# MoE overflow-block table: computed along the free axis on VectorE in place of the per-partition rows and the TensorE broadcast

A Trainium2 kernel in raw Bass, reviewed for correctness before it was run.

## The reference

~~~python
import jax, jax.numpy as jnp
from jax import lax
import numpy as np
D_MODEL = 1024
BATCH = 1
SEQ = 256
DEPTH = 1
DEC_BATCH = 8
DEC_SEQ = 8
PAST_LEN = 2048
PAGE_SIZE = 128
N_META = 16
D_MIX = D_MODEL
C_A = D_MIX // 2
HEAD_A = 64
H_A = C_A // HEAD_A
C_B = D_MIX - C_A
CONV_W = 31
D_DECAY_LORA = 64
D_AAA_LORA = 64
D_GATE_LORA = 128
SHIFT_COLS = 3 * C_A + D_DECAY_LORA + D_AAA_LORA + D_GATE_LORA
IN_COLS = SHIFT_COLS + 2 * C_B
N_EXPERTS = 32
TOP_K = 4
D_FF = D_MODEL
SWIGLU_LIMIT = 7.0
SWIGLU_ALPHA = 1.702
MOE_BLOCK = 128
RMS_EPS = 1e-5
LN_EPS = 1e-5
GN_EPS = 64e-5
kernel_name = "rwkv7_conformer_conv_moe_hybrid_step"
def rms_norm(x, g):
    xf = x.astype(jnp.float32)
    return xf * lax.rsqrt(jnp.mean(xf * xf, axis=-1, keepdims=True) + RMS_EPS) * g.astype(jnp.float32)
def layer_norm(x, w, b):
    mu = jnp.mean(x, axis=-1, keepdims=True)
    var = jnp.mean(jnp.square(x - mu), axis=-1, keepdims=True)
    return (x - mu) * lax.rsqrt(var + LN_EPS) * w.astype(jnp.float32) + b.astype(jnp.float32)
def heads(a):
    return a.reshape(*a.shape[:-1], H_A, HEAD_A)
def wkv7_scan(s0, r, decay, k, v, kk, kka):
    def step(s, inp):
        r_t, w_t, k_t, v_t, kk_t, b_t = inp
        sa = jnp.einsum('bhvk,bhk->bhv', s, kk_t)
        s = s * w_t[:, :, None, :] - sa[..., None] * b_t[:, :, None, :] + v_t[..., None] * k_t[:, :, None, :]
        y = jnp.einsum('bhvk,bhk->bhv', s, r_t)
        return s, y
    xs = tuple(jnp.moveaxis(a, 1, 0) for a in (r, decay, k, v, kk, kka))
    s, ys = lax.scan(step, s0.astype(jnp.float32), xs)
    return jnp.moveaxis(ys, 0, 1), s
def rwkv7_mix(p_a, prev_row, wkv0, tshift_mu, decay_w0, decay_w2, iclr_a0, iclr_a2, gate_g2,
              k_k, k_a, r_k, lnx_w, lnx_b):
    p_prev = jnp.concatenate([prev_row[:, None, :].astype(p_a.dtype), p_a[:, :-1]], axis=1)
    xs = p_a + (p_prev - p_a) * tshift_mu
    r, k, v, w_lo, a_lo, g_lo = jnp.split(
        xs, [C_A, 2 * C_A, 3 * C_A, 3 * C_A + D_DECAY_LORA, 3 * C_A + D_DECAY_LORA + D_AAA_LORA], axis=-1)
    w = -jax.nn.softplus(-(decay_w0 + jnp.tanh(w_lo) @ decay_w2)) - 0.5
    decay = jnp.exp(-jnp.exp(w))
    a = jax.nn.sigmoid(iclr_a0 + a_lo @ iclr_a2)
    g = jax.nn.sigmoid(g_lo) @ gate_g2
    kk = heads(k * k_k)
    kk = kk / jnp.maximum(jnp.sqrt(jnp.sum(kk * kk, axis=-1, keepdims=True)), 1e-12)
    k = k * (1.0 + (a - 1.0) * k_a)
    rh, kh, vh, ah = heads(r), heads(k), heads(v), heads(a)
    y, s_new = wkv7_scan(wkv0, rh, heads(decay), kh, vh, kk, kk * ah)
    mu = jnp.mean(y, axis=-1, keepdims=True)
    var = jnp.mean(jnp.square(y - mu), axis=-1, keepdims=True)
    y = ((y - mu) * lax.rsqrt(var + GN_EPS)).reshape(*y.shape[:-2], C_A) * lnx_w + lnx_b
    bonus = jnp.sum(rh * kh * r_k, axis=-1, keepdims=True) * vh
    y = (y + bonus.reshape(*bonus.shape[:-2], C_A)) * g
    return y, s_new, p_a[:, -1]
def conv_mix(p_b, buf, glu_b, dw_weight, dw_bias, conv_ln_w, conv_ln_b):
    u = p_b + glu_b
    u = u[..., :C_B] * jax.nn.sigmoid(u[..., C_B:])
    ext = jnp.concatenate([buf.astype(u.dtype), u], axis=1)
    z = lax.conv_general_dilated(ext, dw_weight.astype(ext.dtype)[:, None, :], window_strides=(1,),
                                 padding='VALID', dimension_numbers=('NWC', 'WIO', 'NWC'),
                                 feature_group_count=C_B) + dw_bias
    z = layer_norm(z, conv_ln_w, conv_ln_b)
    z = z * jax.nn.sigmoid(z)
    return z, ext[:, -(CONV_W - 1):]
def moe_ffn(h, w_router, b_router, w_gate, b_gate, w_up, b_up, w_down, b_down):
    n = h.shape[0]
    logits = (h @ w_router + b_router).astype(jnp.float32)
    top_val, top_idx = lax.top_k(logits, TOP_K)
    gates = jax.nn.softmax(top_val, axis=-1)
    n_assign = n * TOP_K
    flat_e = top_idx.reshape(-1)
    order = jnp.argsort(flat_e)
    sorted_e = flat_e[order]
    counts = jnp.bincount(flat_e, length=N_EXPERTS)
    padded = (counts + MOE_BLOCK - 1) // MOE_BLOCK * MOE_BLOCK
    pad_end = jnp.cumsum(padded)
    pad_start = pad_end - padded
    start = jnp.cumsum(counts) - counts
    dest = pad_start[sorted_e] + jnp.arange(n_assign) - start[sorted_e]
    n_blocks = (n_assign + N_EXPERTS * (MOE_BLOCK - 1) + MOE_BLOCK - 1) // MOE_BLOCK
    tok = order // TOP_K
    row_token = jnp.full((n_blocks * MOE_BLOCK,), n, jnp.int32).at[dest].set(tok.astype(jnp.int32))
    block_expert = jnp.minimum(jnp.searchsorted(pad_end, jnp.arange(n_blocks) * MOE_BLOCK, side='right'),
                               N_EXPERTS - 1)
    h_pad = jnp.concatenate([h, jnp.zeros((1, h.shape[1]), h.dtype)], axis=0)
    xb = h_pad[row_token].reshape(n_blocks, MOE_BLOCK, h.shape[1])
    def expert_block(args):
        xe, e = args
        gt = jnp.minimum(xe @ w_gate[e] + b_gate[e], SWIGLU_LIMIT)
        up = jnp.clip(xe @ w_up[e] + b_up[e], -SWIGLU_LIMIT, SWIGLU_LIMIT)
        return ((up + 1.0) * gt * jax.nn.sigmoid(SWIGLU_ALPHA * gt)) @ w_down[e] + b_down[e]
    yb = lax.map(expert_block, (xb, block_expert)).reshape(n_blocks * MOE_BLOCK, -1)
    contrib = yb[dest] * gates.reshape(-1)[order][:, None]
    return jax.ops.segment_sum(contrib, tok, num_segments=n)
def layer(x, prev_row, wkv0, conv_buf, norm_mix, w_in, tshift_mu, decay_w0, decay_w2, iclr_a0, iclr_a2,
          gate_g2, k_k, k_a, r_k, lnx_w, lnx_b, glu_b, dw_weight, dw_bias, conv_ln_w, conv_ln_b, w_out,
          norm_ffn, w_router, b_router, w_gate, b_gate, w_up, b_up, w_down, b_down):
    h = rms_norm(x, norm_mix)
    p = h @ w_in
    y_a, wkv_new, row_new = rwkv7_mix(p[..., :SHIFT_COLS], prev_row, wkv0, tshift_mu, decay_w0, decay_w2,
                                      iclr_a0, iclr_a2, gate_g2, k_k, k_a, r_k, lnx_w, lnx_b)
    y_b, buf_new = conv_mix(p[..., SHIFT_COLS:], conv_buf, glu_b, dw_weight, dw_bias, conv_ln_w, conv_ln_b)
    x = x + jnp.concatenate([y_a, y_b], axis=-1) @ w_out
    h2 = rms_norm(x, norm_ffn)
    b, t, d = h2.shape
    x = x + moe_ffn(h2.reshape(b * t, d), w_router, b_router, w_gate, b_gate, w_up, b_up,
                    w_down, b_down).reshape(b, t, d)
    return x, wkv_new, row_new, buf_new
def setup_inputs(seed: int = 0) -> dict:
    key = jax.random.key(seed)
    ks = jax.random.split(key, 40)
    L = DEPTH
    def nrm(k, shape, s):
        return jax.random.normal(k, shape, jnp.float32) * s
    return {
        "x_prompt": nrm(ks[0], (BATCH, SEQ, D_MODEL), 1.0),
        "x_sample": nrm(ks[1], (DEC_BATCH, DEC_SEQ, D_MODEL), 1.0),
        "state_wkv": nrm(ks[2], (L, DEC_BATCH, H_A, HEAD_A, HEAD_A), 0.3),
        "state_shift": nrm(ks[3], (L, DEC_BATCH, SHIFT_COLS), 1.0),
        "state_conv": nrm(ks[4], (L, DEC_BATCH, CONV_W - 1, C_B), 0.5),
        "meta_tokens": nrm(ks[5], (N_META, D_MODEL), 1.0),
        "norm_mix": 1.0 + nrm(ks[6], (L, D_MODEL), 0.02),
        "w_in": nrm(ks[7], (L, D_MODEL, IN_COLS), D_MODEL ** -0.5),
        "tshift_mu": jax.random.uniform(ks[8], (L, SHIFT_COLS), jnp.float32),
        "decay_w0": jax.random.uniform(ks[9], (L, C_A), jnp.float32, minval=-5.0, maxval=0.0),
        "decay_w2": nrm(ks[10], (L, D_DECAY_LORA, C_A), 0.1),
        "iclr_a0": nrm(ks[11], (L, C_A), 0.1),
        "iclr_a2": nrm(ks[12], (L, D_AAA_LORA, C_A), D_AAA_LORA ** -0.5),
        "gate_g2": nrm(ks[13], (L, D_GATE_LORA, C_A), D_GATE_LORA ** -0.5),
        "k_k": 0.85 + nrm(ks[14], (L, C_A), 0.02),
        "k_a": 1.0 + nrm(ks[15], (L, C_A), 0.02),
        "r_k": nrm(ks[16], (L, H_A, HEAD_A), 0.1),
        "lnx_w": 1.0 + nrm(ks[17], (L, C_A), 0.02),
        "lnx_b": nrm(ks[18], (L, C_A), 0.01),
        "glu_b": nrm(ks[19], (L, 2 * C_B), 0.02),
        "dw_weight": nrm(ks[20], (L, CONV_W, C_B), CONV_W ** -0.5),
        "dw_bias": nrm(ks[21], (L, C_B), 0.02),
        "conv_ln_w": 1.0 + nrm(ks[22], (L, C_B), 0.02),
        "conv_ln_b": nrm(ks[23], (L, C_B), 0.01),
        "w_out": nrm(ks[24], (L, D_MIX, D_MODEL), D_MIX ** -0.5),
        "norm_ffn": 1.0 + nrm(ks[25], (L, D_MODEL), 0.02),
        "w_router": nrm(ks[26], (L, D_MODEL, N_EXPERTS), D_MODEL ** -0.5),
        "b_router": nrm(ks[27], (L, N_EXPERTS), 0.01),
        "w_gate": nrm(ks[28], (L, N_EXPERTS, D_MODEL, D_FF), D_MODEL ** -0.5),
        "b_gate": nrm(ks[29], (L, N_EXPERTS, D_FF), 0.02),
        "w_up": nrm(ks[30], (L, N_EXPERTS, D_MODEL, D_FF), D_MODEL ** -0.5),
        "b_up": nrm(ks[31], (L, N_EXPERTS, D_FF), 0.02),
        "w_down": nrm(ks[32], (L, N_EXPERTS, D_FF, D_MODEL), D_FF ** -0.5),
        "b_down": nrm(ks[33], (L, N_EXPERTS, D_MODEL), 0.02),
        "norm_final": 1.0 + nrm(ks[34], (D_MODEL,), 0.02),
    }
def reference(x_prompt, x_sample, state_wkv, state_shift, state_conv, meta_tokens, norm_mix, w_in,
              tshift_mu, decay_w0, decay_w2, iclr_a0, iclr_a2, gate_g2, k_k, k_a, r_k, lnx_w, lnx_b,
              glu_b, dw_weight, dw_bias, conv_ln_w, conv_ln_b, w_out, norm_ffn, w_router, b_router,
              w_gate, b_gate, w_up, b_up, w_down, b_down, norm_final):
    b_p = x_prompt.shape[0]
    meta = jnp.broadcast_to(meta_tokens.astype(x_prompt.dtype)[None], (b_p, N_META, D_MODEL))
    xp = jnp.concatenate([meta, x_prompt], axis=1)
    xs = x_sample
    zero_row = jnp.zeros((b_p, SHIFT_COLS), jnp.float32)
    zero_wkv = jnp.zeros((b_p, H_A, HEAD_A, HEAD_A), jnp.float32)
    zero_buf = jnp.zeros((b_p, CONV_W - 1, C_B), jnp.float32)
    wkv_p, shift_p, conv_p, wkv_s, shift_s, conv_s = [], [], [], [], [], []
    for l in range(DEPTH):
        lw = tuple(a[l] for a in (norm_mix, w_in, tshift_mu, decay_w0, decay_w2, iclr_a0, iclr_a2, gate_g2,
                                  k_k, k_a, r_k, lnx_w, lnx_b, glu_b, dw_weight, dw_bias, conv_ln_w,
                                  conv_ln_b, w_out, norm_ffn, w_router, b_router, w_gate, b_gate, w_up,
                                  b_up, w_down, b_down))
        xp, sw, sr, sc = layer(xp, zero_row, zero_wkv, zero_buf, *lw)
        wkv_p.append(sw); shift_p.append(sr); conv_p.append(sc)
        xs, sw, sr, sc = layer(xs, state_shift[l], state_wkv[l], state_conv[l], *lw)
        wkv_s.append(sw); shift_s.append(sr); conv_s.append(sc)
    y_prompt = rms_norm(xp, norm_final)[:, N_META:].astype(x_prompt.dtype)
    y_sample = rms_norm(xs, norm_final).astype(x_sample.dtype)
    return (y_prompt, y_sample, jnp.stack(wkv_p), jnp.stack(shift_p), jnp.stack(conv_p),
            jnp.stack(wkv_s), jnp.stack(shift_s), jnp.stack(conv_s))
_drawn_inputs = setup_inputs
def setup_inputs(seed=0):
    import zlib
    import numpy as np
    out = dict(_drawn_inputs(seed))
    spreads = {}
    factors = {'lnx_w': 3.252,
     'b_gate': 7.01,
     'b_up': 8.0,
     'b_down': 6.601,
     'norm_final': 8.09,
     'lnx_b': 3.953,
     'conv_ln_b': 3.904}
    for name, (base, spread) in spreads.items():
        noise = np.random.default_rng([zlib.crc32(name.encode()), seed]).standard_normal(out[name].shape)
        drawn = base * np.exp(spread * noise) if base else spread * noise
        out[name] = __import__('jax').numpy.asarray(drawn.astype(out[name].dtype))
    for name, factor in factors.items():
        out[name] = (out[name] * factor).astype(out[name].dtype)
    return out
~~~

## The kernel before

This version passed the check below.

Parts that the change does not touch are left out, as marked.

~~~python
from contextlib import ExitStack
import concourse.bass as bass
from concourse import mybir
ALU = mybir.AluOpType
ACT = mybir.ActivationFunctionType
AX = mybir.AxisListType
F32 = mybir.dt.float32
BF16 = mybir.dt.bfloat16
I32 = mybir.dt.int32
U32 = mybir.dt.uint32
P = 128
DM = 1024
KC = DM // P
META, SEQ = 16, 256
NPR = META + SEQ
NSEQ, SL = 8, 8
NSA = NSEQ * SL
NT = NPR + NSA
TILES = [(0, 128), (128, 128), (256, NT - 256)]
CA, CB = 512, 512
NH, HD = 8, 64
NPAIR = NH // 2
NBA = 14
SHC = NBA * P
CW = 31
HIST = CW - 1
NE, TOPK = 32, 4
LIMIT, ALPHA = 7.0, 1.702
RMS_EPS, LN_EPS, GN_EPS = 1e-5, 1e-5, 64e-5
HALF_DECAY = 0.6065306597126334
UNIT = 2048
RING = 8
UNITS_IN = 11
UNITS_OUT = 4
UPRE = UNITS_IN + UNITS_OUT
UPAIR = 24
C = 64
NOVER = 20
NBLK = NE + NOVER + 2
PAIRS, OPAIRS = NE // 2, NOVER // 2
OUT_ORDER = [2, 3, 0, 1]
IN_ORDER = [7, 9, 8, 10, 6, 2, 3, 0, 1, 4, 5]
CHUNKS = [0, 64, 128, 192, 256, NPR]
LEVELS = [6, 6, 6, 6, 4, 3]
EXTP = HIST + NPR
EXTS = HIST + SL
def build(nc, a):
    ctx = ExitStack()
    with ctx:
        stage_sems = []
        def sem(name):
            return ctx.enter_context(nc.semaphore(name))
        def lsem(name):
            stage_sems.append(nc.alloc_semaphore(name))
# ... lines 55 to 59 left out
        bank = ctx.enter_context(nc.psum_tensor("bank", [P, 8, 512], F32))
        ring = ctx.enter_context(nc.sbuf_tensor("ring", [P, RING, UNIT], F32))
        arena_words = 36800
        arena = ctx.enter_context(nc.sbuf_tensor("arena", [P, arena_words], F32))
# ... lines 64 to 70 left out
        def take(*shape, dt=F32):
# ... lines 72 to 80 left out
            return shaped(v, *shape)
        def b3(ap, n):
            return ap.unsqueeze(2).broadcast_to([ap.shape[0], ap.shape[1], n])
        def b2(ap, n):
            return ap.unsqueeze(1).broadcast_to([ap.shape[0], n, ap.shape[1]])
        ident = take(P)
# ... lines 87 to 111 left out
        ZBD = take(NPAIR, P)
# ... lines 113 to 118 left out
        NVEC = 70
# ... lines 120 to 238 left out
        with nc.Block() as block:
# ... lines 240 to 278 left out
            def _(pool):
                nc.gpsimd.iota(icol, [[1, P]], base=0, channel_multiplier=0).then_inc(iota_done, 1)
                nc.gpsimd.iota(irow, [[0, P]], base=0, channel_multiplier=1).then_inc(iota_done, 1)
                link = chain(pool, pool_step)
                nc.gpsimd.memset(edge[:, :, 0:1], 0.0)
# ... lines 284 to 287 left out
                for n, cb in enumerate(order):
# ... lines 289 to 298 left out
                    elif cb < NBA:
# ... lines 300 to 306 left out
                        nc.gpsimd.tensor_tensor(by_seq(diff[:, b, :]), edge_sample(b, 0, SL),
                                                edge_sample(b, 1, SL), ALU.subtract).then_inc(diff_ready, 1)
                        nc.gpsimd.tensor_copy(lastc[:, cb:cb + 1], edge_prompt(b, NPR, 1))
                        nc.gpsimd.tensor_copy(lastc[:, NBA:].rearrange("p (s b) -> p s b", b=NBA)[:, :, cb:cb + 1],
# ... lines 311 to 399 left out
            def _(pe):
# ... lines 401 to 404 left out
                nc.tensor.transpose(bank[:, 7, 2 * P:2 * P + NSEQ * NBA], vrow[0:NSEQ * NBA, 2, :],
                                    ident[0:NSEQ * NBA, 0:NSEQ * NBA]).then_inc(rows_turned, 1)
                for i, (t0, n) in enumerate(TILES):
                    pe.wait_ge(xn_ready, i + 1)
# ... lines 409 to 437 left out
                for j in range(4):
                    nc.tensor.matmul(bank[:, j, 0:NT], loraw[0:64, 0, j * P:j * P + P], lor_tanh,
                                     start=True, stop=True).then_inc(lora_w, 1)
                for j in range(4):
                    nc.tensor.matmul(bank[:, 4 + j, 0:NT], loraw[64:128, 0, j * P:j * P + P], lor_in[64:128, 0, :],
                                     start=True, stop=True).then_inc(lora_a, 1)
                for j in range(4):
                    pe.wait_ge(decay_sig, j + 1)
                    nc.tensor.matmul(bank[:, j, 0:NT], loraw[:, 1, j * P:j * P + P], lor_sig,
                                     start=True, stop=True).then_inc(lora_g, 1)
                for j in range(4):
                    pe.wait_ge(rate_sig, j + 1)
                    pe.wait_ge(kk_sq, 1)
                    nc.tensor.matmul(bank[:, 4 + j, 0:NT], headones, tmpA[:, j, :],
                                     start=True, stop=True).then_inc(kk_sum, 1)
                pe.wait_ge(gate_read, 4)
                pe.wait_ge(last_taken, NBA)
                nc.tensor.transpose(bank[0:NBA * (1 + NSEQ), 0, 0:P], lastc[:, :], ident).then_inc(last_turned, 1)
                for j in range(4):
                    mm = nc.tensor.transpose(bank[0:HIST, 1, j * P:j * P + P], ext_prompt(j, NPR, HIST), ident)
# ... lines 458 to 463 left out
                for j in range(4):
                    nc.tensor.matmul(bank[:, 4 + j, 0:NT], headones, tmpB[:, j, :],
                                     start=True, stop=True).then_inc(rk_sum, 1)
                pe.wait_ge(s0_in, 16)
                pe.wait_ge(last_copied, 1)
# ... lines 469 to 476 left out
            def _(dve):
                link = chain(dve, dve_step)
                V = nc.vector
# ... lines 480 to 642 left out
        S = {n: lsem("scan_" + n) for n in names}
# ... lines 644 to 653 left out
        def scan_block(g):
# ... lines 655 to 657 left out
            with nc.Block() as block:
                @block.gpsimd
                def _(pool):
                    T = nc.gpsimd
# ... lines 662 to 699 left out
                    if pair[1] == 5:
                        b = bufs[1]
                        for j in range(NPAIR):
                            T.tensor_tensor(shaped(Vx[:, j, :], NSEQ, HD), b2(b["Vc"][:, j, :], NSEQ),
                                            b3(seqrow, HD), ALU.mult).then_inc(S["vx_ready"], 1)
                @block.scalar
                def _(act):
                    A = nc.scalar
                    for q, c in enumerate(pair):
# ... lines 709 to 714 left out
                        act.wait_ge(S["lc_ready"], c + 1)
                        A.activation(b["emL"], b["Lc"], ACT.Exp, scale=-1.0).then_inc(S["eml_ready"], 1)
                        A.activation(b["eL"], b["Lc"], ACT.Exp).then_inc(S["el_ready"], 1)
                        act.wait_ge(S["lx_ready"], c + 1)
# ... lines 719 to 742 left out
                    for q, c in enumerate(pair):
# ... lines 744 to 758 left out
                        u = shaped(bk(q, 2 if c == 5 else 1)[:, 0:NPAIR * C], NPAIR, C)
                        A.activation(b["Un"], u, ACT.Identity, scale=-1.0).then_inc(S["un_ready"], 1)
                        for i in range(2):
                            last = A.activation(diag(b["UnBD"], i), half(u, i), ACT.Identity, scale=-1.0)
# ... lines 763 to 771 left out
                def _(pe):
                    M = nc.tensor
# ... lines 774 to 866 left out
                    def finish_y(q, c):
                        pe.wait_ge(S["unbd_ready"], c + 1)
                        y_part(q, bufs[q]["UnBD"], bufs[q]["M2T"], start=False, stop=True).then_inc(S["y_done"], 1)
                    prompt = [(q, c) for q, c in enumerate(pair) if c < 5]
                    for q, c in prompt:
# ... lines 872 to 955 left out
                def _(dve):
                    V = nc.vector
# ... lines 958 to 1019 left out
                    for q, c in enumerate(pair):
# ... lines 1021 to 1025 left out
                        if c == 5:
                            dve.wait_ge(S["zroot_ready"], 1)
                            V.reciprocal(zvar, zvar).then_inc(S["zinv_ready"], 1)
                            dve.wait_ge(S["zinv_ready"], 1)
                            V.tensor_tensor(zT, zT, b2(zvar, 4), ALU.mult).then_inc(S["z_normed"], 1)
                            dve.wait_ge(S["z_normed"], 1)
                            for j in range(4):
# ... lines 1033 to 1050 left out
                        else:
# ... lines 1052 to 1055 left out
                            for j in range(NPAIR):
                                V.tensor_tensor(shaped(Ux[:, j, :], NSEQ, HD), b2(b["Un"][:, j, :], NSEQ),
                                                b3(seqrow, HD), ALU.mult).then_inc(S["ux_ready"], 1)
                            dve.wait_ge(S["z_sig"], 1)
                            V.tensor_tensor(zT, zT, zsq, ALU.mult).then_inc(S["zT_ready"], 1)
# ... lines 1061 to 1064 left out
                            for j, bi in enumerate((0, 3, 2, 1)):
# ... lines 1066 to 1072 left out
                                dve.wait_ge(S["state_sum"], 6 + j)
                                V.tensor_tensor(zn, zn, b3(b["eL"][:, j, SL - 1:C:SL], HD), ALU.mult)\
                                    .then_inc(S["zso_ready"], 1)
        for g in range(3):
# ... lines 1077 to 1090 left out
        ys = take(512)
        brows = arena[:, brows_at:brows_at + 3 * DM].rearrange("p (w d) -> p w d", w=3)
        bmid = take(3, DM, dt=BF16)
        Pm = take(3, C)
# ... lines 1095 to 1097 left out
        esel = take(C, dt=BF16)
        gjunk = arena[:, cursor[0]:cursor[0] + DM]
        cursor[0] += DM
        assert cursor[0] <= arena_words
        flat = arena[:, mixer_start:mixer_start + 8 * 4 * NT]
        sout = shaped(zsBD.rearrange("p a b -> p (a b)"), NSEQ * NPAIR, P)
        zpT = shaped(flat[:, 7488:8000], NPAIR, P)
        ysq = shaped(flat[:, 4096:4096 + 4 * NT], 4, NT)
        h2T = shaped(flat[:, 0:KC * NT], KC, NT)
        at = [KC * NT]
        def bit(*shape, dt=F32):
            n = 1
            for d in shape:
                n *= d
            words = (n + 1) // 2 if dt == BF16 else n
            v = flat[:, at[0]:at[0] + words]
            at[0] += words
            assert at[0] <= 4096
            if dt != F32:
                v = v.bitcast(dt)
            return shaped(v, *shape)
        wr = bit(KC, NE)
        brow = bit(NE)
        gffn2 = bit(KC)
        lgT = ys[:, 0:3 * P]
        logits = bit(3, NE)
        top = bit(3, 8)
        topi = bit(3, 8, dt=U32)
        topf = bit(3, 8)
        eg = bit(3, TOPK)
        esum = bit(3)
        erec = bit(3)
        hot = shaped(flat[:, 4096:4096 + 3 * TOPK * NE], 3 * TOPK, NE)
        mask = bit(3, NE)
        maskbf = bit(3, NE, dt=BF16)
        cnt, extra, incA, incB, exc, sel, selt = [bit(NE) for _ in range(7)]
        ovf = bit(4)
        dg = bit(2, NOVER)
        step_n = [0]
        F = {n: lsem("f_" + n) for n in [
            "acc_in", "brows_in", "wr_in", "gffn_in", "gfin_in",
            "ymean_done", "y_centered", "y_squared", "yvar_done", "yvar_ready", "yroot_ready", "yT_ready", "dstep",
            "st_turned", "st_copied", "wout_tile", "acc_ready", "ssq_ready", "ms_ready", "rms_ready", "hp_ready",
            "h2_turned", "h2T_ready", "wrg_ready", "lt_done", "lt_ready", "logits_done", "top_ready", "eg_ready",
            "mask_ready", "rank_done", "diag_ready",
            "tab_done", "tab_ready", "bias_ready",
            "p_ready", "pg_ready", "esel_ready", "xg_done", "xg_ready", "x_turned", "x_ready", "g_done", "u_done",
            "t1_ready", "sg_ready", "act_ready", "a_turned", "aT_ready", "y_done", "ys_ready", "pgt_done",
            "pgt_ready", "cmb_done", "cmb_read", "mstep", "pstep", "fin_ms", "fin_root", "fin_ready", "lgt_zeroed"]}
        def gate_src(w, e, u):
            return w[0][bass.ds(e, 1)].rearrange("o (p c) n -> p (o c) n", c=KC)[:, 2 * u:2 * u + 2, :]
        def down_src(w, e, u):
            return w[0][bass.ds(e, 1)].rearrange("o (c p) n -> p (o c) n", p=P)[:, 2 * u:2 * u + 2, :]
        UNITS = [(w, h, u) for h in range(2) for w in ("w_gate", "w_up", "w_down") for u in range(4)]
        def load_expert_unit(sp, it, n, experts):
            w, h, u = UNITS[n]
            src = (down_src if w == "w_down" else gate_src)(a[w], experts[h], u)
            sp.wait_ge(unit_used, it * UPAIR + (UPRE + n - RING + 1))
            sp.dma_start(slot(UPRE + n, DM), src).then_inc(unit_landed[(UPRE + n) % RING], 16)
        def wait_expert_unit(pe, it, n):
            t = UPRE + n
            pe.wait_ge(unit_landed[t % RING], it * (16 * UPAIR // RING) + 16 * (t // RING + 1))
        CMB_BANKS = [6, 7, 0, 1, 6, 7]
        H2_BANKS = [6, 0, 2]
        def over_pairs(eng, body):
            n_over = eng.value_load(blocktab[0:1, NBLK:NBLK + 1], min_val=0, max_val=NOVER)
            with eng.If(n_over > 0):
                with eng.Fori(PAIRS, PAIRS + OPAIRS) as it:
                    with eng.If(n_over > (it - PAIRS) * 2):
                        body(it)
        with nc.Block() as block:
            @block.sync
            def _(sp):
                sp.dma_start(acc[0:META, 0, :], a["meta_tokens"]).then_inc(F["acc_in"], 16)
                sp.dma_start(acc[META:P, 0, :], a["x_prompt"][0, 0:P - META, :]).then_inc(F["acc_in"], 16)
                sp.dma_start(acc[:, 1, :], a["x_prompt"][0, P - META:2 * P - META, :]).then_inc(F["acc_in"], 16)
                sp.dma_start(acc[0:META, 2, :], a["x_prompt"][0, 2 * P - META:SEQ, :]).then_inc(F["acc_in"], 16)
                sp.dma_start(acc[META:META + NSA, 2, :],
                             a["x_sample"].rearrange("s t d -> (s t) d")).then_inc(F["acc_in"], 16)
                sp.dma_start(wr, a["w_router"][0].rearrange("(c p) e -> p c e", c=KC)).then_inc(F["wr_in"], 16)
                sp.dma_start(brow, a["b_router"].broadcast_to([P, NE])).then_inc(F["wr_in"], 16)
                sp.dma_start(gffn2, a["norm_ffn"][0].rearrange("(c p) -> p c", c=KC),
                             allow_slow_non_contiguous=True).then_inc(F["wr_in"], 16)
                sp.dma_start(gffn, a["norm_ffn"][0].rearrange("(p c) -> p c", c=KC)).then_inc(F["gffn_in"], 16)
                for i, nm in enumerate(("b_gate", "b_up", "b_down")):
# ... lines 1183 to 1190 left out
                def body(it):
                    es = [sp.value_load(blocktab[0:1, bass.ds(it * 2 + h, 1)], min_val=0, max_val=NE - 1)
                          for h in range(2)]
                    for n in range(UPAIR):
                        load_expert_unit(sp, it, n, es)
                sp.wait_ge(F["tab_ready"], 1)
                over_pairs(sp, body)
                for i in range(3):
# ... lines 1199 to 1211 left out
            def _(pool):
                T = nc.gpsimd
# ... lines 1214 to 1216 left out
                pstep(T.tensor_copy(bias3[0:NE], brows[0:NE]))
                pstep(T.tensor_tensor(brows[0:NE], brows[0:NE], bias3[0:NE], ALU.subtract))
                pstep(T.tensor_copy(bmid[0:NE], brows[0:NE]))
                pstep(T.tensor_tensor(brows[0:NE], brows[0:NE], bmid[0:NE], ALU.subtract))
                pstep(T.tensor_copy(bias3[NE:2 * NE], bmid[0:NE]))
                pstep(T.tensor_copy(bias3[2 * NE:3 * NE], brows[0:NE]))
                nc.gpsimd.sem_inc(F["bias_ready"], 1)
            @block.scalar
            def _(act):
                A = nc.scalar
# ... lines 1227 to 1257 left out
                def block_of(n):
                    act.wait_ge(F["t1_ready"], n + 1)
                    A.activation(sg, t1, ACT.Sigmoid, scale=ALPHA).then_inc(F["sg_ready"], 1)
                    act.wait_ge(F["xg_done"], n + 2)
                    A.copy(xg, bank[:, 3, :]).then_inc(F["xg_ready"], 1)
# ... lines 1263 to 1271 left out
                with act.Fori(0, PAIRS) as it:
                    body(it)
                act.wait_ge(F["tab_ready"], 1)
                over_pairs(act, body)
                for i, (t0, n) in enumerate(TILES):
# ... lines 1277 to 1280 left out
            def _(pe):
                M = nc.tensor
# ... lines 1283 to 1333 left out
                for i in range(3):
                    mm = M.transpose(bank[:, 7, NE * i:NE * i + NE], lgT[0:NE, i * P:i * P + P], ident[0:NE, 0:NE])
                mm.then_inc(F["logits_done"], 1)
                def turn_states(groups):
                    for n in groups:
                        if n >= 2:
                            pe.wait_ge(F["st_copied"], n - 1)
                        for q in range(4):
                            src = zso[:, n // 2, C * (4 * (n % 2) + q):C * (4 * (n % 2) + q) + C] if n < 8 \
                                else Zc[:, q, :]
                            mm = M.transpose(bank[0:C, n % 2, q * P:q * P + P], src, ident)
                        mm.then_inc(F["st_turned"], 1)
                turn_states(range(4))
                pe.wait_ge(F["mask_ready"], 1)
                for i, (t0, n) in enumerate(TILES):
                    o = bank[:, 3, NE * i:NE * i + NE]
                    for k in range(i):
                        M.matmul(o, onesbf, maskbf[:, k, :], start=(k == 0), stop=False)
                    M.matmul(o, tribf[0:n, :], maskbf[0:n, i, :], start=(i == 0), stop=True)
                for i, (t0, n) in enumerate(TILES):
                    mm = M.matmul(bank[:, 3, NE * 3:NE * 4], onesbf[0:n, :], maskbf[0:n, i, :],
                                  start=(i == 0), stop=(i == 2))
                mm.then_inc(F["rank_done"], 1)
                turn_states(range(4, 6))
                pe.wait_ge(F["hp_ready"], 3)
# ... lines 1359 to 1365 left out
                def turn_x(n):
                    pe.wait_ge(F["xg_ready"], n + 1)
                    for m in range(4):
                        mm = M.transpose(bank[:, 5, m * P:m * P + P], xg[:, m * P:m * P + P], ident)
                    mm.then_inc(F["x_turned"], 1)
                def product(it, first, b, tokens, w3):
# ... lines 1372 to 1380 left out
                    for hb in range(2):
                        mm = M.matmul(bank[64 * hb:64 * hb + 64, b, :], esel[0:3 * NE, :],
                                      bias3[0:3 * NE, w3, 512 * hb:512 * hb + 512], start=False, stop=True)
                    return mm
                def block_of(it, h):
                    n = it * 2 + h
                    pe.wait_ge(F["x_ready"], n + 1)
                    pe.wait_ge(F["esel_ready"], n + 1)
                    pe.wait_ge(F["cmb_read"], n * 6 + 2)
                    product(it, 12 * h, 0, xT, 0).then_inc(F["g_done"], 1)
                    product(it, 12 * h + 4, 1, xT, 1).then_inc(F["u_done"], 1)
                    gather(n + 1)
                    pe.wait_ge(F["act_ready"], n + 1)
                    for m in range(4):
                        mm = M.transpose(bank[:, 4, m * P:m * P + P], sw[:, m * P:m * P + P], ident)
                    mm.then_inc(F["a_turned"], 1)
                    turn_x(n + 1)
                    pe.wait_ge(F["aT_ready"], n + 1)
                    product(it, 12 * h + 8, 2, aT, 2).then_inc(F["y_done"], 1)
                    pe.wait_ge(F["pg_ready"], n + 1)
                    for i, (t0, m) in enumerate(TILES):
                        mm = M.transpose(bank[:, 4, i * P:i * P + m], Pg[0:m, i, :, :], ident[0:m, 0:m])
                    mm.then_inc(F["pgt_done"], 1)
                    pe.wait_ge(F["ys_ready"], n + 1)
                    pe.wait_ge(F["pgt_ready"], n + 1)
                    for i, (t0, m) in enumerate(TILES):
                        if i == 0:
                            pe.wait_ge(F["cmb_read"], n * 6 + 4)
                        if i == 2:
                            pe.wait_ge(F["cmb_read"], n * 6 + 6)
                        for hb in range(2):
                            M.matmul(bank[0:m, CMB_BANKS[2 * i + hb], :], PgT[64 * hb:64 * hb + 64, i, 0:m],
                                     ys[64 * hb:64 * hb + 64, :], start=True, stop=True).then_inc(F["cmb_done"], 1)
                def body(it):
                    for h in range(2):
                        block_of(it, h)
                gather(0)
                turn_states(range(6, 9))
                turn_x(0)
                pe.wait_ge(F["diag_ready"], 1)
                M.matmul(bank[:, 2, 0:2 * NOVER], ones[0:NOVER, :], dg[0:NOVER, :, :].rearrange("p a b -> p (a b)"),
                         start=True, stop=True).then_inc(F["tab_done"], 1)
                pe.wait_ge(F["tab_ready"], 1)
                pe.wait_ge(F["st_copied"], 9)
                with pe.Fori(0, PAIRS) as it:
                    body(it)
                over_pairs(pe, body)
            @block.vector
            def _(dve):
                V = nc.vector
                link = chain(dve, F["dstep"])
                for j in range(4):
                    dve.wait_ge(F["ymean_done"], j + 1)
                    V.scalar_tensor_tensor(yT[:, j, :], bank[:, 6 + j % 2, 0:NT], -1.0 / HD, yT[:, j, :],
                                           ALU.mult, ALU.add).then_inc(F["y_centered"], 1)
                dve.wait_ge(F["y_centered"], 4)
                V.tensor_tensor(ysq, yT, yT, ALU.mult).then_inc(F["y_squared"], 1)
                for j in range(4):
                    dve.wait_ge(F["yvar_done"], j + 1)
                    V.tensor_scalar(ysq[:, j, :], bank[:, 6 + j % 2, 0:NT], 1.0 / HD, GN_EPS, ALU.mult, ALU.add)\
                        .then_inc(F["yvar_ready"], 1)
                for j in range(4):
                    dve.wait_ge(F["yroot_ready"], j + 1)
                    last = V.reciprocal(ysq[:, j, :], ysq[:, j, :])
                link(last)
                link(V.tensor_tensor(yT, yT, ysq, ALU.mult))
                for j in range(4):
                    last = V.tensor_scalar(yT[:, j, :], yT[:, j, :], vecA[:, V_LW + j:V_LW + j + 1],
                                           vecA[:, V_LB + j:V_LB + j + 1], ALU.mult, ALU.add)
                link(last)
                link(V.tensor_tensor(yT, yT, bonT, ALU.add))
                V.tensor_tensor(yT, yT, gT, ALU.mult).then_inc(F["yT_ready"], 1)
                dve.wait_ge(F["wr_in"], 48)
                V.tensor_tensor(wr, wr, b3(gffn2, NE), ALU.mult).then_inc(F["wrg_ready"], 1)
                link(V.memset(small[:, 24:27], 0.0))
                dve.wait_ge(F["acc_in"], 16 * 5)
                for i, (t0, n) in enumerate(TILES):
                    if i < 2:
                        dve.wait_ge(F["wout_tile"], i + 1)
                    else:
# ... lines 1461 to 1472 left out
                for i, (t0, n) in enumerate(TILES):
                    V.tensor_scalar(hp[0:n, i, :].rearrange("t (c p) -> t c p", c=KC),
                                    acc[0:n, i, :].rearrange("t (p c) -> t c p", c=KC),
                                    small[0:n, 28 + i:29 + i], None, ALU.mult).then_inc(F["hp_ready"], 1)
                dve.wait_ge(F["logits_done"], 1)
                for i in range(3):
# ... lines 1479 to 1483 left out
                link(last)
                V.tensor_tensor(eg, top[:, :, 0:TOPK], top[:, :, 0:1].broadcast_to([P, 3, TOPK]), ALU.subtract)\
                    .then_inc(F["top_ready"], 1)
                for i in range(3):
# ... lines 1488 to 1490 left out
                for i in range(3):
                    last = V.tensor_tensor(hot[:, TOPK * i:TOPK * i + TOPK, :], b2(exp_iota, TOPK),
                                           b3(topf[:, i, 0:TOPK], NE), ALU.is_equal)
                link(last)
                def over_k(dst, src):
# ... lines 1496 to 1499 left out
                over_k(mask, hot)
                V.tensor_copy(maskbf, mask).then_inc(F["mask_ready"], 1)
                dve.wait_ge(F["rank_done"], 1)
                link(V.scalar_tensor_tensor(rankm, bank[:, 3, 0:3 * NE].rearrange("p (i e) -> p i e", e=NE), 1.0,
                                            mask, ALU.add, ALU.mult))
                link(V.tensor_scalar(rankm, rankm, -1.0, None, ALU.add))
                link(V.tensor_copy(cnt, bank[:, 3, NE * 3:NE * 4]))
                V.memset(blockbase[:, 0:NE], 0.0)
                link(V.tensor_copy(blocktab[:, 0:NE], exp_iota))
                def expert_of(n):
                    return dve.value_load(blocktab[0:1, bass.ds(n, 1)], min_val=0, max_val=NE - 1)
                def make_p(n, e, stepped):
                    stepped(V.tensor_scalar(rk, rankm[:, :, bass.ds(e, 1)], blockbase[:, bass.ds(n, 1)], None,
                                            ALU.subtract))
                    for i, (t0, m) in enumerate(TILES):
                        last = V.tensor_scalar(Pm[0:m, i, :], slot_iota[0:m, :], rk[0:m, i:i + 1], None,
                                               ALU.is_equal)
                    last.then_inc(F["p_ready"], 1)
                def make_pg(e):
                    for i, (t0, m) in enumerate(TILES):
                        last = V.tensor_scalar(Pg[0:m, i], b2(slot_iota[0:m, :], 2), rk[0:m, i:i + 1],
                                               gates[0:m, i, bass.ds(e, 1)], ALU.is_equal, ALU.mult)
                    last.then_inc(F["pg_ready"], 1)
                    V.tensor_scalar(esel[0:3 * NE, :], ones[0:3 * NE, 0:C], expert_row[0:3 * NE, bass.ds(e, 1)], None,
                                    ALU.mult).then_inc(F["esel_ready"], 1)
                def take_x(n):
                    dve.wait_ge(F["x_turned"], n + 1)
                    g = gffn.rearrange("p (h m) -> p m h", h=2)
                    V.tensor_tensor(xT, bank[:, 5, :].rearrange("p (m h s) -> p m h s", m=4, h=2),
                                    g.unsqueeze(3).broadcast_to([P, 4, 2, C]), ALU.mult).then_inc(F["x_ready"], 1)
                def stepped0(ins):
                    ins.then_inc(F["mstep"], 1)
                    dve.wait_ge(F["mstep"], 1)
                dve.wait_ge(F["bias_ready"], 1)
                e0 = expert_of(0)
                make_p(0, e0, stepped0)
                dve.wait_ge(F["eg_ready"], 1)
                link(V.tensor_tensor(esum, eg[:, :, 0], eg[:, :, 1], ALU.add))
                for k in range(2, TOPK):
                    link(V.tensor_tensor(esum, esum, eg[:, :, k], ALU.add))
                link(V.reciprocal(erec, esum))
                link(V.tensor_tensor(eg, eg, b3(erec, TOPK), ALU.mult))
                for i in range(3):
                    h = hot[:, TOPK * i:TOPK * i + TOPK, :]
                    last = V.tensor_tensor(h, h, b3(eg[:, i, :], NE), ALU.mult)
                link(last)
                over_k(gates, hot)
                make_pg(e0)
                dve.wait_ge(F["gffn_in"], 16)
                take_x(0)
                link(V.tensor_scalar(extra, cnt, float(C), None, ALU.is_gt))
                for b in range(2, -(-NT // C)):
                    link(V.scalar_tensor_tensor(extra, cnt, float(C * b), extra, ALU.is_gt, ALU.add))
                link(V.tensor_copy(incA, extra))
                src, dst = incA, incB
                for d in (1, 2, 4, 8, 16):
                    V.tensor_copy(dst[:, 0:d], src[:, 0:d])
                    link(V.tensor_tensor(dst[:, d:NE], src[:, d:NE], src[:, 0:NE - d], ALU.add))
                    src, dst = dst, src
                link(V.tensor_tensor(exc, src, extra, ALU.subtract))
                link(V.tensor_scalar(selt, exc, rowf, None, ALU.is_le))
                link(V.scalar_tensor_tensor(sel, src, rowf, selt, ALU.is_gt, ALU.mult))
                link(V.tensor_tensor_reduce(out=selt, in0=sel, in1=exp_iota, scale=1.0, scalar=0.0, op0=ALU.mult,
                                            op1=ALU.add, accum_out=ovf[:, 0:1]))
                link(V.tensor_tensor_reduce(out=selt, in0=sel, in1=exc, scale=1.0, scalar=0.0, op0=ALU.mult,
                                            op1=ALU.add, accum_out=ovf[:, 1:2]))
                link(V.tensor_tensor_reduce(out=selt, in0=sel, in1=sel, scale=1.0, scalar=0.0, op0=ALU.mult,
                                            op1=ALU.add, accum_out=ovf[:, 2:3]))
                link(V.tensor_tensor(ovf[:, 1:2], rowf, ovf[:, 1:2], ALU.subtract))
                link(V.tensor_scalar(ovf[:, 1:2], ovf[:, 1:2], 1.0, float(C), ALU.add, ALU.mult))
                link(V.tensor_scalar(ovf[:, 3:4], ovf[:, 2:3], -8192.0, 8192.0, ALU.mult, ALU.add))
                link(V.tensor_tensor(ovf[:, 1:2], ovf[:, 1:2], ovf[:, 3:4], ALU.add))
                V.tensor_scalar(dg[0:NOVER, 0, :], ident[0:NOVER, 0:NOVER], ovf[0:NOVER, 0:1], None, ALU.mult)
                V.tensor_scalar(dg[0:NOVER, 1, :], ident[0:NOVER, 0:NOVER], ovf[0:NOVER, 1:2], None, ALU.mult)\
                    .then_inc(F["diag_ready"], 1)
                V.memset(blockbase[:, NE + NOVER:NBLK], 8192.0)
                V.memset(blocktab[:, NE + NOVER:NBLK], 0)
                V.tensor_copy(blocktab[:, NBLK:NBLK + 1], src[:, NE - 1:NE])
                dve.wait_ge(F["tab_done"], 1)
                V.tensor_copy(blocktab[:, NE:NE + NOVER], bank[:, 2, 0:NOVER])
                V.tensor_copy(blockbase[:, NE:NE + NOVER], bank[:, 2, NOVER:2 * NOVER]).then_inc(F["tab_ready"], 1)
                dve.wait_ge(F["tab_ready"], 1)
                def block_of(n, e_next, stepped):
                    dve.wait_ge(F["xg_done"], n + 1)
                    dve.wait_ge(F["esel_ready"], n + 1)
                    make_p(n + 1, e_next, stepped)
                    dve.wait_ge(F["g_done"], n + 1)
                    V.tensor_scalar(t1, bank[:, 0, :], LIMIT, None, ALU.min).then_inc(F["t1_ready"], 1)
                    dve.wait_ge(F["u_done"], n + 1)
                    stepped(V.tensor_scalar(u1, bank[:, 1, :], LIMIT, -LIMIT, ALU.min, ALU.max))
                    stepped(V.scalar_tensor_tensor(u1, u1, 1.0, t1, ALU.add, ALU.mult))
                    dve.wait_ge(F["sg_ready"], n + 1)
                    V.tensor_tensor(sw, u1, sg, ALU.mult).then_inc(F["act_ready"], 1)
                    take_x(n + 1)
                    dve.wait_ge(F["pgt_done"], n + 1)
                    make_pg(e_next)
                    for i, (t0, m) in enumerate(TILES):
                        for hb in range(2):
                            k = 2 * i + hb
                            dve.wait_ge(F["cmb_done"], n * 6 + (k + 1))
                            o = acc[0:m, i, 512 * hb:512 * hb + 512]
                            V.tensor_tensor(o, o, bank[0:m, CMB_BANKS[k], :], ALU.add).then_inc(F["cmb_read"], 1)
                STEPS = 6
                def body(it):
                    n = [0]
                    def stepped(ins):
                        n[0] += 1
                        ins.then_inc(F["mstep"], 1)
                        dve.wait_ge(F["mstep"], it * STEPS + (1 + n[0]))
                    es = [expert_of(it * 2 + 1), expert_of(it * 2 + 2)]
                    for h in range(2):
                        block_of(it * 2 + h, es[h], stepped)
                    assert n[0] == STEPS
                dve.sem_inc(F["cmb_read"], 4)
# ... lines 1614 to 1617 left out
                for i, (t0, n) in enumerate(TILES):
                    link(V.tensor_tensor_reduce(out=hp[0:n, i, :], in0=acc[0:n, i, :], in1=acc[0:n, i, :], scale=1.0,
                                                scalar=0.0, op0=ALU.mult, op1=ALU.add,
                                                accum_out=small[0:n, 40 + i:41 + i]))
                    V.tensor_scalar(small[0:n, 32 + i:33 + i], small[0:n, 40 + i:41 + i], 1.0 / DM, RMS_EPS,
                                    ALU.mult, ALU.add).then_inc(F["fin_ms"], 1)
# ... lines 1624 to 1628 left out
_INS = ['x_prompt', 'x_sample', 'state_wkv', 'state_shift', 'state_conv', 'meta_tokens', 'norm_mix', 'w_in',
# ... lines 1630 to 1632 left out
_OUTS = [("y_prompt", (1, SEQ, DM)), ("y_sample", (NSEQ, SL, DM)), ("wkv_prompt", (1, 1, NH, HD, HD)),
         ("shift_prompt", (1, 1, SHC)), ("conv_prompt", (1, 1, HIST, CB)), ("wkv_sample", (1, NSEQ, NH, HD, HD)),
         ("shift_sample", (1, NSEQ, SHC)), ("conv_sample", (1, NSEQ, HIST, CB))]
def kernel(**inputs):
# ... lines 1637 to 1641 left out
    for name in _INS:
        v = _np.ascontiguousarray(inputs[name])
        arrays[f"in_{name}_dram"] = v
        aps[name] = nc.dram_tensor(f"in_{name}_dram", v.shape, mybir.dt.from_np(v.dtype), kind="ExternalInput").ap()
    for name, shape in _OUTS:
        aps[name] = nc.dram_tensor(f"out_{name}_dram", shape, F32, kind="ExternalOutput").ap()
# ... lines 1648 to 1651 left out
~~~

## The change

The change builds the table of overflow expert blocks (expert number and rank base for up to 20 extra blocks) entirely on VectorE. Every partition already holds all expert counts, so a `[P, 3*NOVER, NE]` scratch compares block number against the exclusive and inclusive prefix sums, multiplies in expert index and prefix, and folds the 32 experts with a halving add tree. This drops the diagonal matrices, the TensorE matmul that broadcast the table, its PSUM bank and the `diag_ready`/`tab_done` handshakes. TensorE now waits for `tab_ready` only before the overflow pairs, where it reads the table.

~~~diff
--- before.py
+++ after.py
@@ -1129,19 +1129,18 @@
         erec = bit(3)
         hot = shaped(flat[:, 4096:4096 + 3 * TOPK * NE], 3 * TOPK, NE)
         mask = bit(3, NE)
         maskbf = bit(3, NE, dt=BF16)
-        cnt, extra, incA, incB, exc, sel, selt = [bit(NE) for _ in range(7)]
-        ovf = bit(4)
-        dg = bit(2, NOVER)
+        cnt, extra, incA, incB, exc = [bit(NE) for _ in range(5)]
+        over_at = mixer_start + 6 * 4 * NT
+        sel3 = shaped(arena[:, over_at:over_at + 3 * NOVER * NE], 3 * NOVER, NE)
         step_n = [0]
         F = {n: lsem("f_" + n) for n in [
             "acc_in", "brows_in", "wr_in", "gffn_in", "gfin_in",
             "ymean_done", "y_centered", "y_squared", "yvar_done", "yvar_ready", "yroot_ready", "yT_ready", "dstep",
             "st_turned", "st_copied", "wout_tile", "acc_ready", "ssq_ready", "ms_ready", "rms_ready", "hp_ready",
             "h2_turned", "h2T_ready", "wrg_ready", "lt_done", "lt_ready", "logits_done", "top_ready", "eg_ready",
-            "mask_ready", "rank_done", "diag_ready",
-            "tab_done", "tab_ready", "bias_ready",
+            "mask_ready", "rank_done", "tab_ready", "bias_ready",
             "p_ready", "pg_ready", "esel_ready", "xg_done", "xg_ready", "x_turned", "x_ready", "g_done", "u_done",
             "t1_ready", "sg_ready", "act_ready", "a_turned", "aT_ready", "y_done", "ys_ready", "pgt_done",
             "pgt_ready", "cmb_done", "cmb_read", "mstep", "pstep", "fin_ms", "fin_root", "fin_ready", "lgt_zeroed"]}
         def gate_src(w, e, u):
@@ -1416,15 +1415,12 @@
                         block_of(it, h)
                 gather(0)
                 turn_states(range(6, 9))
                 turn_x(0)
-                pe.wait_ge(F["diag_ready"], 1)
-                M.matmul(bank[:, 2, 0:2 * NOVER], ones[0:NOVER, :], dg[0:NOVER, :, :].rearrange("p a b -> p (a b)"),
-                         start=True, stop=True).then_inc(F["tab_done"], 1)
-                pe.wait_ge(F["tab_ready"], 1)
                 pe.wait_ge(F["st_copied"], 9)
                 with pe.Fori(0, PAIRS) as it:
                     body(it)
+                pe.wait_ge(F["tab_ready"], 1)
                 over_pairs(pe, body)
             @block.vector
             def _(dve):
                 V = nc.vector
@@ -1556,29 +1552,26 @@
                     V.tensor_copy(dst[:, 0:d], src[:, 0:d])
                     link(V.tensor_tensor(dst[:, d:NE], src[:, d:NE], src[:, 0:NE - d], ALU.add))
                     src, dst = dst, src
                 link(V.tensor_tensor(exc, src, extra, ALU.subtract))
-                link(V.tensor_scalar(selt, exc, rowf, None, ALU.is_le))
-                link(V.scalar_tensor_tensor(sel, src, rowf, selt, ALU.is_gt, ALU.mult))
-                link(V.tensor_tensor_reduce(out=selt, in0=sel, in1=exp_iota, scale=1.0, scalar=0.0, op0=ALU.mult,
-                                            op1=ALU.add, accum_out=ovf[:, 0:1]))
-                link(V.tensor_tensor_reduce(out=selt, in0=sel, in1=exc, scale=1.0, scalar=0.0, op0=ALU.mult,
-                                            op1=ALU.add, accum_out=ovf[:, 1:2]))
-                link(V.tensor_tensor_reduce(out=selt, in0=sel, in1=sel, scale=1.0, scalar=0.0, op0=ALU.mult,
-                                            op1=ALU.add, accum_out=ovf[:, 2:3]))
-                link(V.tensor_tensor(ovf[:, 1:2], rowf, ovf[:, 1:2], ALU.subtract))
-                link(V.tensor_scalar(ovf[:, 1:2], ovf[:, 1:2], 1.0, float(C), ALU.add, ALU.mult))
-                link(V.tensor_scalar(ovf[:, 3:4], ovf[:, 2:3], -8192.0, 8192.0, ALU.mult, ALU.add))
-                link(V.tensor_tensor(ovf[:, 1:2], ovf[:, 1:2], ovf[:, 3:4], ALU.add))
-                V.tensor_scalar(dg[0:NOVER, 0, :], ident[0:NOVER, 0:NOVER], ovf[0:NOVER, 0:1], None, ALU.mult)
-                V.tensor_scalar(dg[0:NOVER, 1, :], ident[0:NOVER, 0:NOVER], ovf[0:NOVER, 1:2], None, ALU.mult)\
-                    .then_inc(F["diag_ready"], 1)
+                pth = b3(exp_iota[:, 0:NOVER], NE)
+                found = sel3[:, 2 * NOVER:3 * NOVER, :]
+                link(V.tensor_tensor(found, b2(exc, NOVER), pth, ALU.is_le))
+                link(V.tensor_tensor(sel3[:, 0:NOVER, :], b2(src, NOVER), pth, ALU.is_gt))
+                link(V.tensor_tensor(found, found, sel3[:, 0:NOVER, :], ALU.mult))
+                V.tensor_tensor(sel3[:, 0:NOVER, :], found, b2(exp_iota, NOVER), ALU.mult)
+                link(V.tensor_tensor(sel3[:, NOVER:2 * NOVER, :], found, b2(exc, NOVER), ALU.mult))
+                for d in (16, 8, 4, 2, 1):
+                    link(V.tensor_tensor(sel3[:, :, 0:d], sel3[:, :, 0:d], sel3[:, :, d:2 * d], ALU.add))
+                base = blockbase[:, NE:NE + NOVER]
+                link(V.tensor_tensor(base, exp_iota[:, 0:NOVER], sel3[:, NOVER:2 * NOVER, 0], ALU.subtract))
+                link(V.tensor_scalar(base, base, 1.0, float(C), ALU.add, ALU.mult))
+                V.tensor_scalar(found[:, :, 0], found[:, :, 0], -8192.0, 8192.0, ALU.mult, ALU.add)
+                V.tensor_copy(blocktab[:, NE:NE + NOVER], sel3[:, 0:NOVER, 0])
                 V.memset(blockbase[:, NE + NOVER:NBLK], 8192.0)
                 V.memset(blocktab[:, NE + NOVER:NBLK], 0)
-                V.tensor_copy(blocktab[:, NBLK:NBLK + 1], src[:, NE - 1:NE])
-                dve.wait_ge(F["tab_done"], 1)
-                V.tensor_copy(blocktab[:, NE:NE + NOVER], bank[:, 2, 0:NOVER])
-                V.tensor_copy(blockbase[:, NE:NE + NOVER], bank[:, 2, NOVER:2 * NOVER]).then_inc(F["tab_ready"], 1)
+                link(V.tensor_copy(blocktab[:, NBLK:NBLK + 1], src[:, NE - 1:NE]))
+                V.tensor_tensor(base, base, found[:, :, 0], ALU.add).then_inc(F["tab_ready"], 1)
                 dve.wait_ge(F["tab_ready"], 1)
                 def block_of(n, e_next, stepped):
                     dve.wait_ge(F["xg_done"], n + 1)
                     dve.wait_ge(F["esel_ready"], n + 1)
~~~

## The check

The check is the build for the chip, then a run in the instruction-level simulator with its race detector on. The run must end, and the outputs must be finite and agree with the reference within bounds. The ways it can end:

A. it passes
B. a data race: two accesses to the same memory (SBUF, PSUM or DRAM) that nothing orders, a PSUM bank conflict among them
C. a semaphore race: a wait that different increments can meet, or an increment or clear that is not ordered with a wait and can change what the wait sees
D. deadlock or hang: instructions wait on each other for ever, whether the build finds the cycle, the simulator stops, or the run times out
E. NaN or inf turns up in an output or on the way
F. wrong values: finite, but they differ from the reference by more than the check allows
G. a read of memory that was never written or still holds another tile's data, or an access out of bounds
H. the build refuses the kernel: no space, an operand or instruction that the hardware rules do not allow, or a check of the builder such as low-precision accumulation
I. the chip stops the program with an error

## The review, before the run

**Scratch placement (least trusted).** `over_at = mixer_start + 6 * 4 * NT` with NT = 336 gives offset 8064, and 3·20·32 = 1920 words end at 9984. The `flat` region ends at 10752, so the view is in bounds.

The visible tenants of `flat` all end below 8064:
- `h2T` occupies 0–2688 and the `bit` pieces stay under 4096.
- `hot` occupies 4096–4480 and `ysq` 4096–5440.
- `zpT` occupies 7488–8000.

What the mixer kept in arrays 6 and 7 is not shown. If it was `yT` or `zT`, the last use is the output projection, whose tiles VectorE has already waited for on `wout_tile` and, for the last tile, `unit_used`; if it was `gT` or `bonT`, the last use is VectorE's own add and multiply into `yT`, which later links cover. Scan buffers lie behind the block boundary. A clash needs something still live, or an earlier access that nothing orders. `flat` is declared as eight arrays of final-phase scratch, which argues against that without excluding it. `brows` is also harmless, because VectorE has passed `dve.wait_ge(F["bias_ready"], 1)`.

**Same-engine ordering.** The Trainium skill's "VectorE: DVE Perf Modes" says a VectorE read after a VectorE write needs a semaphore.
- `exc` is linked; both comparisons and the product into `found` are linked.
- The unlinked product into rows 0–19 is followed by the linked one into rows 20–39, before the tree.
- Each of the five tree steps is linked. The output equals `in0` exactly and `in1` is the disjoint upper half.
- Both `base` steps are linked.
- The unlinked `found[:, :, 0]` update is covered by the linked copy into `blocktab[:, NBLK:NBLK + 1]`, which precedes the final add.

**Initialisation.** `found` fills rows 40–59, the second comparison fills 0–19, and the `exc` product fills 20–39. All 60 rows are written before the tree reads them.

**Values.** For block p, the mask is `exc[e] <= p < inc[e]`, so at most one expert matches. Folding 16, 8, 4, 2, 1 covers all 32 entries. The base is `(p - exc + 1)*64`, plus 8192 when the match count is 0, as before. An unmatched block gets expert 0, inside the `value_load` bounds. Counts come from a matmul with `onesbf` columns, so all partitions agree and no broadcast is needed. All numbers are small integers, exact in fp32.

**Table readers.** `blocktab` entries 32–51, the two padding entries and the count at `NBLK` are all written before or by the instruction that increments `tab_ready`. SP, ACT and PE wait for 1 before `over_pairs`; VectorE waits before its own loop. The regular loop's `expert_of(it * 2 + 2)` reaches index 32 on its last trip, which is already filled.

**Moved PE wait.** PE does not read the table in the first 16 pairs. Its first `product` still waits `cmb_read` at 2, which only `dve.sem_inc(F["cmb_read"], 4)` after the table can meet, so the old ordering survives. `tab_ready` has one increment and never falls, so waiting later cannot hang. VectorE no longer waits for PE inside the table, which removes a dependency. `x_turned` and `st_copied` waits are unchanged.

**PSUM.** Bank 2 loses the table matmul. Its next writer is the down projection after `aT_ready`, long after the h2 transposes were read.

**Names and operands.** No visible use of `sel`, `selt`, `ovf`, `dg`, `diag_ready` or `tab_done` remains. The broadcast comparisons have the form already used for `hot`. Strided `[P, 20]` operands and the fp32-to-int32 copy are ordinary. All VectorE inputs start at partition 0.

**Chances.** A 77%, B 10%, C 1%, D 2%, E 1%, F 5%, G 1%, H 3%, I 0%.

Forecast: A

## The result

The version passed the check.

## Which parts matter

Each of these was run through the same check:

- the change without its part at lines 1427 to 1427 (from `over_pairs(pe, body)`) of the kernel before: passed the check

## Why

**The moved wait and the ordering beneath it.** PE used to wait for `tab_ready` before its regular loop. It now waits only before `over_pairs(pe, body)`, where it loads the overflow count from `blocktab`. The only part run separately is that added wait: with it left out, the kernel still passed.

The code explains why. VectorE first executes `dve.wait_ge(F["tab_ready"], 1)`, and further down `dve.sem_inc(F["cmb_read"], 4)`. PE's first block waits `pe.wait_ge(F["cmb_read"], n * 6 + 2)`, which is 2 for n = 0. The other increments of `cmb_read` shown are in VectorE's `block_of`, later still. PE therefore cannot finish even its first block before the table is complete, and the later wait on `tab_ready` is already met. It states a dependency that `cmb_read` carries. Later waits in PE's loop, such as `pe.wait_ge(F["act_ready"], n + 1)`, are also met by VectorE instructions behind its wait on `tab_ready`, so `cmb_read` is not the sole carrier.

**The removed handshake.** `diag_ready` and `tab_done` lose their producer and consumer together, and both names leave the list. VectorE no longer waits for a PE matmul in the middle of the table. The table needs no broadcast, because the counts come from a matmul with `onesbf[0:n, :]` as the stationary operand, which puts the same column sums on all 128 partitions. `make_p` reads `blockbase[:, bass.ds(n, 1)]` per partition, so all partitions must hold it; the new writes cover all of them.

**VectorE reading its own results.** The comparisons, the product into `found`, every fold step and both steps on `base` go through `link`. Three places do not:
- The product with `exp_iota` is followed by the linked product with `exc`, before the fold reads either.
- The update of `found[:, :, 0]`, the copy into `blocktab[:, NE:NE + NOVER]` and the two memsets are followed by `link(V.tensor_copy(blocktab[:, NBLK:NBLK + 1], ...))`. That one wait covers the final add's read of `found` and the earlier table writes.
- The final add carries the `tab_ready` increment itself.

The Trainium skill's "PSUM — Partial Sum Buffer" calls the VectorE queue strict FIFO and says an increment attached to an engine instruction fires on its completion. Without the link on the count's copy, no wait would separate the update of `found` from the add that reads it. That slip was not run.

**The fold.** Each step writes columns 0 to d−1 and adds the disjoint columns d to 2d−1. With d = 16, 8, 4, 2, 1, all 32 experts reach column 0. Omitting the 16 would lose experts 16 to 31 (not run). Rows 0–19, 20–39 and 40–59 are all written before the fold.

**The values.** At most one expert satisfies `exc <= p < inc`. The base is `(p − exc + 1) * 64`, and an unmatched block gets 8192 more, as the old `ovf` arithmetic did.

**The scratch.** `sel3` spans 8064 to 9984 words past `mixer_start`, inside the 10752 words of `flat` and clear of the tenants shown. The race detector and the output comparison found no clash. The declarations that would name every earlier tenant of that range are among the lines left out.

**Not settled.** Nothing shown says whether the data makes any expert exceed 64 tokens. If none does, the overflow loop is skipped, and the pass does not test the values of the entries; for those the argument is the arithmetic. No timing is shown either.

## On a chip

The Trainium skill's "VectorE: DVE Perf Modes" measures stale same-engine reads on trn2 between two consecutive instructions with no semaphore between them; the code puts a `link` before each such read, so the remaining exposure rests on `chain`, whose body is left out. The new VectorE operands all start at partition 0, so none of the new instructions can be the first one of the quadrant hang on that page. Nothing shown measures the speed or a run on a chip.

## The review in hindsight

The forecast was right. The deciding step was the moved wait: "Its first `product` still waits `cmb_read` at 2, which only `dve.sem_inc(F["cmb_read"], 4)` after the table can meet, so the old ordering survives." The run without the new `tab_ready` wait passed, as that reading predicts. The review stopped one step short of saying that the new wait is therefore redundant.

It also closed the same-engine reads one by one and counted the scratch range, leaving open only the mixer arrays whose declarations are left out.

One real gap: it never asked whether the overflow loop runs on this data. A mistake in the matched entries could have stayed hidden if no expert exceeds 64 tokens, so the value check rested on arithmetic alone.

## What to carry to other kernels

When a wait is moved or dropped, look for another semaphore that already carries the same order: find the consumer's first wait that only an instruction behind a wait on the producer's result can meet. Here `cmb_read` did that, and the run without the moved wait passed.
When per-partition work becomes free-axis scratch, count the new range against every earlier tenant, check that all of it is written before it is folded, and find the wait between each VectorE write and the VectorE read of it.
